# A change to a kernel

A Trainium2 kernel in raw Bass. Each change is traced through the code before it is run; then its result is given, and at the end why.

## The inputs

From the reference program:

~~~python
D_MODEL = 1024
BATCH = 1
SEQ = 1024
DEPTH = 1
DEC_BATCH = 8
DEC_SEQ = 8
PAST_LEN = 256
PAGE_SIZE = 128
N_MEM = 256
A_HEADS = 4
A_QK_DIM = 64
A_V_DIM = 128
A_WIDTH = A_HEADS * A_V_DIM
G_HEADS = 4
G_K_DIM = 64
G_V_DIM = 128
G_WIDTH = G_HEADS * G_V_DIM
G_GATE_RANK = 16
G_GATE_TAU = 16.0
M_HEADS = 4
M_DIM = 128
M_WIDTH = M_HEADS * M_DIM
BRANCH_WIDTH = 512
N_BRANCH = 3
Q_BLOCK = 128
GLA_CHUNK = 64
EPS = 1e-6
IN_SIZES = (A_HEADS * 2 * A_QK_DIM, A_HEADS * 2 * A_QK_DIM, A_WIDTH, A_WIDTH,
            G_HEADS * G_K_DIM, G_HEADS * G_K_DIM, G_WIDTH, G_WIDTH, G_GATE_RANK,
            M_WIDTH, M_WIDTH, N_BRANCH * D_MODEL)
IN_COLS = sum(IN_SIZES)
kernel_name = "hybrid_diffattn_gla_memory_decode_step"
_drawn_inputs = setup_inputs
def setup_inputs(seed: int = 0) -> dict:
    key = jax.random.key(seed)
    ks = jax.random.split(key, 32)
    f32 = jnp.float32
    n_pages = PAST_LEN // PAGE_SIZE
    used = DEC_BATCH * n_pages
    n_pool = used + max(1, used // 4)
    nrm = lambda k, shape, s: jax.random.normal(k, shape, f32) * s
    gain = lambda k, shape: 1.0 + 0.02 * jax.random.normal(k, shape, f32)
    page_table = jax.random.permutation(ks[0], n_pool)[:used].reshape(DEC_BATCH, n_pages).astype(jnp.int32)
    return {
        "x_prompt": nrm(ks[1], (BATCH, SEQ, D_MODEL), 1.0),
        "x_sample": nrm(ks[2], (DEC_BATCH, DEC_SEQ, D_MODEL), 1.0),
        "cache_k_a": nrm(ks[3], (DEPTH, n_pool, PAGE_SIZE, A_HEADS, 2 * A_QK_DIM), 1.0),
        "cache_v_a": nrm(ks[4], (DEPTH, n_pool, PAGE_SIZE, A_HEADS, A_V_DIM), 1.0),
        "page_table": page_table,
        "state_gla": nrm(ks[5], (DEPTH, DEC_BATCH, G_HEADS, G_K_DIM, G_V_DIM), 0.3),
        "cache_mem_k": nrm(ks[6], (DEPTH, DEC_BATCH, N_MEM, M_HEADS, M_DIM), 1.0),
        "cache_mem_v": nrm(ks[7], (DEPTH, DEC_BATCH, N_MEM, M_HEADS, M_DIM), 1.0),
        "mem_prompt": nrm(ks[8], (BATCH, N_MEM, D_MODEL), 1.0),
        "norm_x": gain(ks[9], (DEPTH, D_MODEL)),
        "w_in": nrm(ks[10], (DEPTH, D_MODEL, IN_COLS), D_MODEL ** -0.5),
        "g_qa": gain(ks[11], (DEPTH, A_QK_DIM)),
        "g_ka": gain(ks[12], (DEPTH, A_QK_DIM)),
        "lam": nrm(ks[13], (DEPTH, 4, A_QK_DIM), 0.1),
        "g_oa": gain(ks[14], (DEPTH, A_V_DIM)),
        "w_a2": nrm(ks[15], (DEPTH, G_GATE_RANK, G_HEADS * G_K_DIM), G_GATE_RANK ** -0.5),
        "b_a": nrm(ks[16], (DEPTH, G_HEADS * G_K_DIM), 0.1),
        "g_ob": gain(ks[17], (DEPTH, G_V_DIM)),
        "g_qm": gain(ks[18], (DEPTH, M_DIM)),
        "g_km": gain(ks[19], (DEPTH, M_DIM)),
        "norm_mem": gain(ks[20], (DEPTH, D_MODEL)),
        "w_mkv": nrm(ks[21], (DEPTH, D_MODEL, 2 * M_WIDTH), D_MODEL ** -0.5),
        "w_branch": nrm(ks[22], (DEPTH, N_BRANCH, BRANCH_WIDTH, D_MODEL), BRANCH_WIDTH ** -0.5),
        "w_o": nrm(ks[23], (DEPTH, D_MODEL, D_MODEL), D_MODEL ** -0.5),
    }
def setup_inputs(seed=0):
    import zlib
    import numpy as np
    out = dict(_drawn_inputs(seed))
    spreads = {}
    factors = {'g_qa': 8.0,
     'g_ka': 3.108,
     'lam': 8.0,
     'g_oa': 8.0,
     'g_ob': 8.0,
     'g_qm': 8.0,
     'g_km': 2.905,
     'norm_mem': 2.928}
    for name, (base, spread) in spreads.items():
        noise = np.random.default_rng([zlib.crc32(name.encode()), seed]).standard_normal(out[name].shape)
        drawn = base * np.exp(spread * noise) if base else spread * noise
        out[name] = __import__('jax').numpy.asarray(drawn.astype(out[name].dtype))
    for name, factor in factors.items():
        out[name] = (out[name] * factor).astype(out[name].dtype)
    return out
~~~

## The kernel

This version passes the check below. Parts that the changes do not touch are left out, as marked.

~~~python
import math
from contextlib import ExitStack
import numpy as np
import concourse.bass as bass
from concourse import mybir
F32 = mybir.dt.float32
I32 = mybir.dt.int32
ALU = mybir.AluOpType
ACT = mybir.ActivationFunctionType
AX = mybir.AxisListType
P = 128
D = 1024
KD = D // P
NP_TOK, NS_TOK = 1024, 64
# ... lines 15 to 17 left out
W = 512
# ... lines 19 to 72 left out
    jobs, stage = [], {}
    def add(name, some):
        stage[name] = range(len(jobs), len(jobs) + len(some))
        jobs.extend(some)
    add("X", [("rows", k, t) for t in range(NMEM // P) for k in ("mk", "mv")]
        + [("rows", k, r) for r in range(PT + 1) for k in ("q", "k", "v")])
    add("A", [("cols", "az", f, c) for c in range(3) for f in range(KW)]
        + [("cols", k, f, c) for k in ("gq", "gk") for f in range(2) for c in range(3)])
    add("R", [("cols", "gr", 0, c) for c in range(3)])
    add("V", [("rows", "gv", r) for r in range(PT + 1)])
    add("Z", [("cols", "gz", f, c) for f in range(KW) for c in range(3)])
    pairs = lambda br: [(k, br, f, c) for f in range(KD) for c in range(3) for k in ("gate", "up")]
    add("PA", pairs(0))
    add("MZ", [("cols", "mz", f, c) for f in range(KW) for c in range(3)])
    add("Q", [("rows", "mq", r) for r in range(PT + 1)])
    add("PB", pairs(1))
    add("PM", pairs(2))
    add("O", [("out", r, j) for r in range(PT + 1) for j in range(2)])
    return jobs, stage
JOBS, STAGE = heavy_jobs()
NORMED = {"mk": 128, "q": 64, "k": 64, "mq": 128}
NJ = [n for n, j in enumerate(JOBS) if j[0] == "rows" and j[1] in NORMED]
KJ = [n for n in NJ if JOBS[n][1] in ("k", "mk")]
ZJ = [n for n, j in enumerate(JOBS) if j[0] == "gate" or (j[0] == "cols" and j[1] in ("az", "gz", "mz"))]
def ring_loads():
    first, last = {}, {}
    for n, j in enumerate(JOBS):
        if j[0] == "cols":
            key = (j[1], j[2] // 2)
        elif j[0] in ("gate", "up"):
            key = ("pair", j[1], j[2])
        else:
            continue
        first.setdefault(key, n)
        last[key] = n
    return [(key, last[key]) for key in first]
LOADS = ring_loads()
LOAD_OF = {key: i for i, (key, _) in enumerate(LOADS)}
STEPS_A = H * PT + NB
COPY_AT = {min(H * (k + 1) + 1, H * PT): k for k in range(PT)}
MEAN_AT = {u + 1: k for u, k in COPY_AT.items()}
def heavy_A(u):
    js = STAGE["A"]
# ... lines 116 to 122 stand in the diff
        if u <= H * PT:
            uses += [("a", u - 1, g) for g, _ in groups_A(u - 1)]
        else:
            uses.append(("s", u - 1 - H * PT))
        if u in MEAN_AT:
            uses.append(("mean", MEAN_AT[u]))
    uses.append(("mean", PT))
    for r in range(PT + 1):
        uses += [("kd", r), ("mean", PT + 1 + r)]
    uses += [("norm", n) for n in NJ if n not in STAGE["X"]]
    for i in range(PT):
        uses += [("m", i, 0), ("m", i, 1)]
# ... lines 135 to 140 stand in the diff
ROWS_TILE = lambda r: P if r < PT else NS_TOK
def parts_before(seq, n):
    return sum(1 for x in seq if x < n)
def hybrid_step(nc, x_prompt, x_sample, cache_k, cache_v, page_table, state_gla, mem_k, mem_v,
                mem_prompt, norm_x, w_in, g_qa, g_ka, lam, g_oa, w_a2, b_a, g_ob, g_qm, g_km,
                norm_mem, w_mkv, w_branch, w_o, tab,
                y_prompt, y_sample, ka_prompt, va_prompt, ka_sample, va_sample,
                gla_prompt, gla_sample, mk_prompt, mv_prompt):
    ctx = ExitStack()
    def sb(name, shape, dt=F32):
        return ctx.enter_context(nc.sbuf_tensor(name, shape, dt))
    def sem(name):
        return ctx.enter_context(nc.semaphore(name))
    xs = x_sample.rearrange("b q d -> (b q) d")
    NMT = NMEM // P
    TILES = [(mem_prompt[0, t * P:(t + 1) * P, :], P) for t in range(NMT)] + \
            [(x_prompt[0, t * P:(t + 1) * P, :], P) for t in range(PT)] + [(xs, NS_TOK)]
    NT = len(TILES)
    with ctx:
        arena = sb("arena", [P, 51672])
        def at(off, shape):
            n = int(np.prod(shape))
            v = arena[:, off:off + n]
            if len(shape) == 1:
                return v
            names = "abcd"[:len(shape)]
            return v.rearrange(f"p ({' '.join(names)}) -> p {' '.join(names)}",
                               **{c: s for c, s in zip(names, shape)})
        hT = at(0, [KD, T])
        qT, kT, vA = at(8704, [H, T]), at(13056, [H, T]), at(17408, [9, W])
        w_mem, hT_mem = at(8704, [KD, 2 * W]), at(17408, [KD, NMEM])
        wX = [at(22016 + 4096 * i, [KD, W]) for i in range(3)]
        merged = at(8704, [KD, T])
        w_gv = at(8704, [KD, W])
        azT, gzT = at(22016, [KW, T]), at(26368, [KW, T])
        alibi = at(26368, [H, NP_TOK])
        gqT, gkT = at(30720, [2, T]), at(30720 + 2176, [2, T])
        mqT, mzT = at(30720, [H, T]), at(17408, [KW, T])
        gv = at(17408, [9, W])
        ring = [at(35072 + 2048 * i, [2048]) for i in range(2)]
        mkT, mv = at(39168, [H, NMEM]), at(39168 + 1024, [2, W])
        SCR = 41216
        x_in = [at(SCR + 1024 * i, [D]) for i in range(2)]
# ... lines 184 to 186 left out
        S = [at(SCR + 2048 * i, [2, NP_TOK]) for i in range(2)]
        aT = [at(SCR + 4096 + 1024 * i, [NP_TOK]) for i in range(2)]
# ... lines 189 to 247 left out
        HV = [ctx.enter_context(nc.psum_tensor(f"heavy{i}", [P, W], F32)) for i in range(2)]
        TR = ctx.enter_context(nc.psum_tensor("transposed", [P, W], F32))
# ... lines 250 to 256 left out
        consts_in, consts_ready = sem("consts_in"), sem("consts_ready")
        x_loaded = [sem("x_loaded0"), sem("x_loaded1")]
        root_done, xn_done, xt_full, xt_done = (sem(k) for k in ("root_done", "xn_done", "xt_full", "xt_done"))
        sq_done, gsum_done, groot_done, nrm_done = (sem(k) for k in ("sq_done", "gsum_done", "groot_done", "nrm_done"))
        tr_full, tr_free = sem("tr_full"), sem("tr_free")
        rows_out = [sem("rows_out0"), sem("rows_out1")]
        out_done = sem("out_done")
        tanh_done = sem("tanh_done")
        dve_step, act_step = sem("dve_step"), sem("act_step")
        alibi_in, alibi_ready = sem("alibi_in"), sem("alibi_ready")
        sc_full, sc_read, nmx_ready, p_ready, a_ready = (sem(k) for k in ("sc_full", "sc_read", "nmx_ready", "p_ready", "a_ready"))
        pv_done = sem("pv_done")
        qpad_zero, qpad_ready, new_keys = sem("qpad_zero"), sem("qpad_ready"), sem("new_keys")
        tabs_in, pt_in = sem("tabs_in"), sem("pt_in")
        k_in, v_in = [sem("k_in0"), sem("k_in1")], [sem("v_in0"), sem("v_in1")]
        ktr_full, kts_copied = [sem("ktr_full0"), sem("ktr_full1")], [sem("kts_copied0"), sem("kts_copied1")]
        ss_full, ss_read = sem("ss_full"), sem("ss_read")
        gw_in, lg_full, lg_read, lsig_done, bb_ready = (sem(k) for k in ("gw_in", "lg_full", "lg_read", "lsig_done", "bb_ready"))
        gd_in, gd_exp, kd_ready, kdz_ready, u_full, st_ready = (sem(k) for k in ("gd_in", "gd_exp", "kd_ready", "kdz_ready", "u_full", "st_ready"))
        lv_in, lv_exp, lv_ready, at_full, masked, att_ready = (sem(k) for k in ("lv_in", "lv_exp", "lv_ready", "at_full", "masked", "att_ready"))
        st_in, st_out = [sem(f"st_in{i}") for i in range(3)], [sem(f"st_out{i}") for i in range(3)]
        vb_done, st_zero, bst_ready, bu_full = sem("vb_done"), sem("st_zero"), sem("bst_ready"), sem("bu_full")
        madd_done = sem("madd_done")
        m_full, m_max, m_exp, m_ready, om_full, mt_done = (sem(k) for k in ("m_full", "m_max", "m_exp", "m_ready", "om_full", "mt_done"))
        qm_zero, qm_ready, ms_full = sem("qm_zero"), sem("qm_ready"), sem("ms_full")
        km_in, vm_in = [sem("km_in0"), sem("km_in1")], [sem("vm_in0"), sem("vm_in1")]
        mtr_full, mts_copied = [sem("mtr_full0"), sem("mtr_full1")], [sem("mts_copied0"), sem("mts_copied1")]
        xr_in, y_out = [sem("xr_in0"), sem("xr_in1")], [sem("y_out0"), sem("y_out1")]
        lam_exp, lam_ready = sem("lam_exp"), sem("lam_ready")
        o_full, o_free, osq_done, oroot_done, tail_done = (sem(k) for k in ("o_full", "o_free", "osq_done", "oroot_done", "tail_done"))
        def hv_wait_full(eng, n):
            eng.wait_ge(hv_full[n % 2], n // 2 + 1)
        def hv_wait_free(eng, n):
            eng.wait_ge(hv_free[n % 2], n // 2 + 1)
        def bc(ap, k):
            return ap.unsqueeze(2).to_broadcast([ap.shape[0], ap.shape[1], k])
        def norm_wait(eng, n):
            if JOBS[n][1] in ("k", "mk"):
                eng.wait_ge(nrm_done, KJ.index(n) + 1)
            else:
                hv_wait_free(eng, n)
        def nrm_of(n):
            return (nrmM if JOBS[n][1] == "mq" else nrm)[NJ.index(n) % 2]
        def tanh_reader(n):
# ... lines 301 to 306 stand in the diff
            kind, r = JOBS[n][1], JOBS[n][2]
            dst = {"mk": mkT, "q": qT, "k": kT, "mq": mqT}[kind]
            rows = P if kind == "mk" else ROWS_TILE(r)
            return dst[:, :, r * P:r * P + rows], rows
        def rows_of(r, prompt, sample):
            if r < PT:
                return prompt[0, 0, r * P:(r + 1) * P].rearrange("t h d -> t (h d)")
            return sample[0].rearrange("b q h d -> (b q) (h d)")
        def tail_of(k):
            r = k % (PT + 1)
            n = ROWS_TILE(r)
            return n, (azT if k <= PT else gzT)[:, :, r * P:r * P + n]
        def o_view(ap, n):
            return ap[:, 0:H * n].rearrange("p (h t) -> p h t", h=H)
        ROWS_OUT = [16 * sum(1 for n in KJ if NJ.index(n) % 2 == i) for i in range(2)]
        ROWS_OUT_V = 16 * sum(1 for n in STAGE["X"] if JOBS[n][1] in ("v", "mv"))
        NU = H * PT
        block = ctx.enter_context(nc.Block())
        @block.gpsimd
        def _(pool):
            for n in STAGE["X"]:
                _, kind, r = JOBS[n]
                if kind in ("k", "mk"):
                    pool.wait_ge(nrm_done, KJ.index(n) + 1)
                    dst = (rows_of(r, ka_prompt, ka_sample) if kind == "k" else
                           mk_prompt[0, 0, r * P:(r + 1) * P].rearrange("t h d -> t (h d)"))
                    rows = P if kind == "mk" else ROWS_TILE(r)
                    pool.dma_start(dst, nrm_of(n)[0:rows, :]).then_inc(rows_out[NJ.index(n) % 2], 16)
                elif kind in ("v", "mv"):
                    hv_wait_free(pool, n)
                    if kind == "v":
                        dst, src = rows_of(r, va_prompt, va_sample), vA[0:ROWS_TILE(r), r, :]
                    else:
                        dst, src = mv_prompt[0, 0, r * P:(r + 1) * P].rearrange("t h d -> t (h d)"), mv[:, r, :]
                    pool.dma_start(dst, src).then_inc(out_done, 16)
            pool.memset(qpadA, 0.0).then_inc(qpad_zero, 1)
            pool.wait_ge(qpad_zero, 1)
            pool.wait_ge(tr_free, TRN["norm", STAGE["X"][-3]] + 1)
            for c in range(2):
                for h in range(H):
                    x = 16 * h + 8 * c
                    if c or h:
                        pool.wait_ge(qpad_ready, H * c + h)
# ... lines 350 to 353 left out
            pool.wait_ge(tr_free, TRN["norm", STAGE["X"][-2]] + 1)
# ... lines 355 to 367 left out
            pool.wait_ge(tr_free, TRN["norm", STAGE["Q"][-1]] + 1)
# ... lines 369 to 392 left out
        def _(sp):
# ... lines 394 to 442 left out
            sp.wait_ge(tr_free, len(NJ) - (PT + 1))
# ... lines 444 to 525 left out
        def _(pe):
            def tr_begin(*use):
                if TRN[use]:
                    pe.wait_ge(tr_free, TRN[use])
# ... lines 530 to 532 left out
            def heavy(n):
                job = JOBS[n]
                bank = HV[n % 2]
                hv_begin(n)
                if job[0] == "rows":
# ... lines 538 to 548 left out
                    for k in range(KD):
                        last = nc.tensor.matmul(bank[0:rows, :], src[:, k, r * P:r * P + rows],
                                                w[:, k, :], start=(k == 0), stop=(k == KD - 1))
                elif job[0] == "out":
# ... lines 553 to 556 left out
                    for k in range(KD):
                        last = nc.tensor.matmul(bank[0:rows, :], merged[:, k, r * P:r * P + rows],
                                                w_out[:, k, j * W:(j + 1) * W], start=(k == 0), stop=(k == KD - 1))
                else:
# ... lines 561 to 578 left out
                        pe.wait_ge(*((tail_done, PT + 1), (tail_done, 2 * (PT + 1)), (mt_done, PT + 1))[kind])
                    for k in range(kb):
                        last = nc.tensor.matmul(bank[0:m, 0:cw], w[:, k, :], src[:, k, c0:c0 + cw],
                                                start=(k == 0), stop=(k == kb - 1))
                last.then_inc(hv_full[n % 2], 1)
            def x_transposes(t):
                rows = TILES[t][1]
                pe.wait_ge(xn_done, t + 1)
                for j in range(2):
                    if t >= 1:
                        pe.wait_ge(xt_done, 2 * (t - 1) + j + 1)
                    for k in range(4):
                        last = nc.tensor.transpose(sc_all[:, j, k * P:k * P + rows],
                                                   xn[0:rows, (4 * j + k) * P:(4 * j + k + 1) * P],
                                                   ident[0:rows, 0:rows])
                    last.then_inc(xt_full, 1)
            def norm_transposes(n):
                _, rows = norm_dest(n)
                norm_wait(pe, n)
                tr_begin("norm", n)
                for h in range(H):
                    last = nc.tensor.transpose(TR[:, h * P:h * P + rows], nrm_of(n)[0:rows, h * P:(h + 1) * P],
                                               ident[0:rows, 0:rows])
                last.then_inc(tr_full, 1)
            x_transposes(0)
            for n in STAGE["X"]:
                kind, r = JOBS[n][1], JOBS[n][2]
                heavy(n)
                if kind in ("mk", "q") and (t := r + (0 if kind == "mk" else NMT)) + 1 < NT:
                    x_transposes(t + 1)
                if n - 1 in NJ:
                    norm_transposes(n - 1)
            def scores(u):
                i, h = u // H, u % H
                nk = (i + 1) * P
                for c in range(2):
                    if u:
                        pe.wait_ge(sc_read, 2 * (u - 1) + c + 1)
                    for j in range(0, nk, W):
                        w = min(W, nk - j)
                        last = nc.tensor.matmul(sc_all[:, 2 * c + j // W, 0:w],
                                                qT[64 * c:64 * c + 64, h, i * P:(i + 1) * P],
                                                kT[64 * c:64 * c + 64, h, j:j + w], start=True, stop=True)
# ... lines 622 to 630 stand in the diff
                i, h = u // H, u % H
# ... lines 632 to 638 stand in the diff
                last.then_inc(pv_done, 1)
            def page_transposes(b, kp, kin, n_in):
                pe.wait_ge(kin[b % 2], n_in * (b // 2 + 1))
                for g in range(2):
                    if b:
                        pe.wait_ge(kts_copied[g], b)
                    for h in range(H):
                        last = nc.tensor.transpose(sc_all[:, g, h * P:(h + 1) * P],
                                                   kp[b % 2][:, g, h * P:(h + 1) * P], ident[:, :])
                    last.then_inc(ktr_full[g], 1)
            def sample_scores(b):
                if b == 0:
                    pe.wait_ge(qpad_ready, 2 * H)
                    pe.wait_ge(new_keys, 2)
                else:
                    pe.wait_ge(ss_read, b)
                for g in range(2):
                    pe.wait_ge(kts_copied[g], b + 1)
                for h in range(H):
                    last = nc.tensor.matmul(sc_all[0:64, 2, 0:NSK], qpadA[:, h, b, :], kTsA[b % 2][:, h, :],
                                            start=(h == 0), stop=(h == H - 1))
                last.then_inc(ss_full, 1)
            def sample_weights(b):
                pe.wait_ge(a_ready, NU + b + 1)
                tr_begin("s", b)
                for j in range(3):
                    m = min(P, NSK - j * P)
                    last = nc.tensor.matmul(TR[0:m, 32 * j:32 * j + 32], Ps[b % 2][0:64, j * P:j * P + m],
                                            comb_t[0:64, :], start=True, stop=True)
                last.then_inc(tr_full, 1)
            def sample_values(b):
                if b == 0:
                    pe.wait_ge(o_free, PT)
                pe.wait_ge(tr_free, TRN["s", b] + 1)
                pe.wait_ge(v_in[b % 2], 32 * (b // 2 + 1))
                for h in range(H):
                    for j in range(3):
                        m = min(P, NSK - j * P)
                        v = vpage[b % 2][:, j, h * P:(h + 1) * P] if j < 2 else vA[0:m, PT, h * P:(h + 1) * P]
                        last = nc.tensor.matmul(OB[:, h * NS_TOK + QB * b:h * NS_TOK + QB * (b + 1)], v,
                                                aTs[b % 2][0:m, j, QB * h:QB * (h + 1)],
                                                start=(j == 0), stop=(j == 2))
                last.then_inc(pv_done, 1)
            def tail_mean(k):
                n, _ = tail_of(k)
                pe.wait_ge(osq_done, k + 1)
                tr_begin("mean", k)
                nc.tensor.matmul(TR[:, 0:H * n], meanm[:, :], sq[:, 0:H * n], start=True, stop=True)\
                    .then_inc(tr_full, 1)
            pe.wait_ge(tr_free, TRN["norm", STAGE["X"][-2]] + 1)
            hv_wait_free(pe, STAGE["X"][-1])
            for u in range(STEPS_A + 1):
                jobs = heavy_A(u) if u < STEPS_A else []
                if u < NU:
                    scores(u)
                if 2 <= u <= NU:
                    values(u - 2)
                if u == NU:
                    pe.wait_ge(sc_read, 2 * NU)
                    page_transposes(0, kpage, k_in, 32)
                elif NU < u < STEPS_A:
                    sample_scores(u - NU)
# ... lines 701 to 716 stand in the diff
                    sample_scores(0)
                    page_transposes(1, kpage, k_in, 32)
                if u in MEAN_AT:
                    tail_mean(MEAN_AT[u])
            heavy(STAGE["R"][0])
            tail_mean(PT)
            heavy(STAGE["R"][1])
            heavy(STAGE["R"][2])
            heavy(STAGE["V"][0])
            pe.wait_ge(gw_in, 32)
            for c, (c0, cw) in enumerate(CH):
                hv_wait_free(pe, STAGE["R"][c])
                for k in range(2):
                    x = 2 * c + k
                    if x >= 4:
                        pe.wait_ge(lg_read, x - 3)
                    nc.tensor.matmul(sc_all[:, x % 4, 0:cw], wa2[0:16, k * P:(k + 1) * P], gr[0:16, c0:c0 + cw],
                                     start=True, stop=True).then_inc(lg_full, 1)
            for n in list(STAGE["V"])[1:] + list(STAGE["Z"]):
                heavy(n)
            def decayed_transposed(r):
                n = ROWS_TILE(r)
                pe.wait_ge(kd_ready, r + 1)
                tr_begin("kd", r)
                for k in range(2):
                    last = nc.tensor.transpose(TR[0:n, k * P:(k + 1) * P], kd[:, k, 0:n], ident[:, :])
                last.then_inc(tr_full, 1)
            def level(r, lc):
                n, x = ROWS_TILE(r), lc % 2
                pe.wait_ge(lv_ready, lc + 1)
                if lc >= 2:
                    pe.wait_ge(masked, lc - 1)
                for k in range(2):
                    last = nc.tensor.matmul(sc_all[0:n, x, 2 * n * k:2 * n * (k + 1)], kz[x][:, k, 0:n],
                                            qz[x][:, :, k, 0:n], start=True, stop=True)
                last.then_inc(at_full, 1)
            def updates(r, j, count, done, full):
                n = ROWS_TILE(r)
                pe.wait_ge(kdz_ready, count + 1)
                for k in range(2):
                    last = nc.tensor.matmul(sc_all[:, 2 + j, 256 * k:256 * (k + 1)], kdz[j][0:n, k, :],
                                            gv[0:n, r, 256 * k:256 * (k + 1)], start=True, stop=True)
                last.then_inc(full, 1)
# ... lines 760 to 819 left out
            for n in list(STAGE["MZ"])[1:]:
                heavy(n)
            norm_jobs_Q()
            def m_scores(i):
                b0 = 2 * (i % 2)
                if i >= 2:
                    pe.wait_ge(m_exp, i - 1)
                for h in range(H):
                    last = nc.tensor.matmul(sc_all[:, b0 + h // 2, NMEM * (h % 2):NMEM * (h % 2 + 1)],
                                            mqT[:, h, i * P:(i + 1) * P], mkT[:, h, :], start=True, stop=True)
                last.then_inc(m_full, 1)
            def m_transposed(i, g):
                tr_begin("m", i, g)
                for x in range(4):
                    h, kb = 2 * g + x // 2, x % 2
                    last = nc.tensor.transpose(TR[:, x * P:(x + 1) * P], Pm[:, h, kb * P:(kb + 1) * P], ident[:, :])
                last.then_inc(tr_full, 1)
            def m_values(i):
# ... lines 838 to 841 left out
                for h in range(H):
                    pe.wait_ge(tr_free, TRN["m", i, h // 2] + 1)
# ... lines 844 to 867 left out
            def m_sample_values(b):
                if b == 0:
                    pe.wait_ge(mt_done, PT)
                pe.wait_ge(tr_free, TRN["ms", b] + 1)
# ... lines 872 to 879 left out
            pe.wait_ge(tr_free, TRN["norm", STAGE["Q"][-1]] + 1)
# ... lines 881 to 893 left out
            for b in range(NB):
# ... lines 895 to 900 left out
                tr_begin("ms", b)
                for kb in range(2):
                    last = nc.tensor.transpose(TR[:, 32 * kb:32 * kb + 32], PsM[0:32, kb * P:(kb + 1) * P],
# ... lines 904 to 911 left out
        def _(act):
# ... lines 913 to 917 left out
            def tr_wait(*use):
                act.wait_ge(tr_full, TRN[use] + 1)
            def heavy(n):
                job = JOBS[n]
                bank = HV[n % 2]
                if job[0] == "rows":
                    _, kind, r = job
                    rows = P if kind in ("mk", "mv") else ROWS_TILE(r)
                    hv_wait_full(act, n)
                    if kind in NORMED:
                        m, g = NJ.index(n), W // NORMED[kind]
                        if m:
                            act.wait_ge(gsum_done, m)
                        nc.scalar.activation(sq[0:rows, :], bank[0:rows, :], ACT.Square).then_inc(sq_done, 1)
                        act.wait_ge(gsum_done, m + 1)
                        nc.scalar.activation(gstat[0:rows, 1, 0:g], gstat[0:rows, 0, 0:g], ACT.Sqrt,
                                             bias=eps[0:rows, :], scale=float(g) / W).then_inc(groot_done, 1)
                    else:
                        dst = {"v": vA, "mv": mv, "gv": gv}[kind][0:rows, r, :]
                        nc.scalar.copy(dst, bank[0:rows, :]).then_inc(hv_free[n % 2], 1)
                elif job[0] == "out":
                    return
                else:
                    _, kind, f, c = job
                    c0, cw = CH[c]
                    if job[0] == "up":
                        return
                    hv_wait_full(act, n)
                    if n in ZJ:
                        m = ZJ.index(n)
                        if m >= 2:
                            hv_wait_free(act, tanh_reader(ZJ[m - 2]))
                        out = nc.scalar.activation(tanh[m % 2][:, 0:cw], bank[:, 0:cw], ACT.Tanh, scale=0.5)
                        out.then_inc(hv_free[n % 2] if job[0] == "gate" else tanh_done, 1)
                    elif kind == "gr":
                        nc.scalar.copy(gr[0:16, c0:c0 + cw], bank[0:16, 0:cw]).then_inc(hv_free[n % 2], 1)
                    else:
                        dst, s = (gqT, 0.125) if kind == "gq" else (gkT, 1.0)
                        nc.scalar.mul(dst[:, f, c0:c0 + cw], bank[:, 0:cw], s).then_inc(hv_free[n % 2], 1)
# ... lines 957 to 961 left out
                settle(nc.scalar.activation(junk[0:n, :], x_in[t % 2][0:n, :], ACT.Square,
                                            accum_out=rstat[0:n, 0:1]))
                nc.scalar.activation(rstat[0:n, 1:2], rstat[0:n, 0:1], ACT.Sqrt, bias=eps[0:n, :],
                                     scale=1.0 / D).then_inc(root_done, 1)
            def norm_evict(n):
                dst, rows = norm_dest(n)
                tr_wait("norm", n)
                src = TR[:, :].rearrange("p (h t) -> p h t", h=H)[:, :, 0:rows]
                g = {"q": GQA, "mq": GQM}.get(JOBS[n][1])
                if g is None:
                    nc.scalar.copy(dst, src).then_inc(tr_free, 1)
                else:
                    nc.scalar.activation(dst, src, ACT.Copy, scale=gcol[:, g:g + 1]).then_inc(tr_free, 1)
            act.wait_ge(consts_ready, 1)
            row_stat(0)
            for n in STAGE["X"]:
                kind, r = JOBS[n][1], JOBS[n][2]
                if kind in ("mk", "q") and (t := r + (0 if kind == "mk" else NMT)) + 1 < NT:
                    row_stat(t + 1)
                heavy(n)
                if n - 1 in NJ:
                    norm_evict(n - 1)
            def tail_square(k):
                n, _ = tail_of(k)
                act.wait_ge(o_free, k + 1)
                if k:
                    act.wait_ge(tr_full, TRN["mean", k - 1] + 1)
                nc.scalar.activation(sq[:, 0:H * n], og[:, 0:H * n], ACT.Square).then_inc(osq_done, 1)
            def tail_root(k):
                n, _ = tail_of(k)
                tr_wait("mean", k)
                if k:
                    act.wait_ge(tail_done, k)
                nc.scalar.activation(rs_t[:, 0:H * n], TR[:, 0:H * n], ACT.Sqrt, bias=eps[:, :]).then_inc(tr_free, 1)
            def exps(u):
                nk = (u // H + 1) * P
                act.wait_ge(nmx_ready, u + 1)
                for c in range(2):
                    last = nc.scalar.activation(S[u % 2][:, c, 0:nk], S[u % 2][:, c, 0:nk], ACT.Exp,
                                                bias=nmx[:, c:c + 1], accum_out=psum_r[:, c:c + 1])
                last.then_inc(p_ready, 1)
            def weights_evict(u, g):
                b0, b1 = groups_A(u)[g]
# ... lines 1005 to 1011 stand in the diff
                    .then_inc(kts_copied[g], 1)
            def sample_exp(b):
                act.wait_ge(nmx_ready, NU + b + 1)
                nc.scalar.activation(Ps[b % 2][0:64, :], Ps[b % 2][0:64, :], ACT.Exp, bias=nmx[0:64, 0:1],
                                     accum_out=psum_r[0:64, 0:1]).then_inc(p_ready, 1)
            def sample_evict(b):
                tr_wait("s", b)
                if b >= 2:
                    act.wait_ge(pv_done, NU + b - 1)
                nc.scalar.copy(aTs[b % 2][:, 0:2, :], TR[:, 0:64].rearrange("p (j n) -> p j n", j=2))
                nc.scalar.copy(aTs[b % 2][0:64, 2, :], TR[0:64, 64:96]).then_inc(tr_free, 1)
            nc.scalar.activation(lam_sum[:, 2:4], lam_sum[:, 0:2], ACT.Exp).then_inc(lam_exp, 1)
            for i in range(2):
                act.wait_ge(rows_out[i], ROWS_OUT[i])
            for u in range(STEPS_A + 1):
                jobs = heavy_A(u) if u < STEPS_A else []
                if 1 <= u <= NU:
# ... lines 1029 to 1035 stand in the diff
                    if u - NU + 1 < NB:
                        if u - NU + 1 >= 2:
# ... lines 1038 to 1049 stand in the diff
                    sample_exp(0)
                if u in COPY_AT:
                    tail_square(COPY_AT[u])
                if u in MEAN_AT:
                    tail_root(MEAN_AT[u])
            tail_square(PT)
            act.wait_ge(out_done, ROWS_OUT_V)
            act.wait_ge(pv_done, NU + NB)
            heavy(STAGE["R"][0])
            tail_root(PT)
            for n in [*list(STAGE["R"])[1:], *list(STAGE["V"])[:2]]:
                heavy(n)
            act.wait_ge(lg_read, 6)
            settle(nc.scalar.activation(lsig, lsig, ACT.Abs))
            settle(nc.scalar.activation(lsig, lsig, ACT.Exp, scale=-1.0))
            nc.scalar.activation(lsig, lsig, ACT.Ln, bias=1.0).then_inc(lsig_done, 1)
            for n in [*list(STAGE["V"])[2:], *STAGE["Z"]]:
                heavy(n)
            def decays(r):
                n, L = ROWS_TILE(r), (GC if r < PT else QB)
                b = bb[:, :, r * P:r * P + n]
                act.wait_ge(gd_in, r + 1)
                if r:
                    act.wait_ge(st_ready, 2 * r)
                nc.scalar.activation(edel[:, :, 0:n], edel[:, :, 0:n], ACT.Exp, scale=1.0 / 16)
                nc.scalar.activation(dlt[:, :, 0:n], b, ACT.Exp, scale=1.0 / 16)
                nc.scalar.activation(dec[:, :, 0:n // L], b.rearrange("p k (c l) -> p k c l", l=L)[:, :, :, L - 1],
                                     ACT.Exp, scale=1.0 / 16).then_inc(gd_exp, 1)
            def decayed_evict(r):
                n = ROWS_TILE(r)
                tr_wait("kd", r)
                if r:
                    act.wait_ge(kdz_ready, 2 * r)
                nc.scalar.copy(kdt[0:n, :], TR[0:n, 0:256]).then_inc(tr_free, 1)
            def level_exps(r, lc):
                n = ROWS_TILE(r)
                act.wait_ge(lv_in, lc + 1)
                nc.scalar.activation(dk[:, :, 0:n], dk[:, :, 0:n], ACT.Exp, scale=-1.0 / 16)
                nc.scalar.activation(dq[:, :, 0:n], dq[:, :, 0:n], ACT.Exp, scale=1.0 / 16).then_inc(lv_exp, 1)
            level_exps(0, 0)
            decays(0)
            for r in range(PT):
                jobs = STAGE["PA"][5 * r:5 * r + 5]
                heavy(jobs[0])
# ... lines 1094 to 1114 left out
            for n in list(STAGE["MZ"])[1:]:
# ... lines 1116 to 1121 left out
            def m_exps(i):
                act.wait_ge(m_max, i + 1)
                if i:
                    act.wait_ge(tr_full, TRN["m", i - 1, 1] + 1)
                b0 = 2 * (i % 2)
                for h in range(H):
                    last = nc.scalar.activation(Pm[:, h, :], sc_all[:, b0 + h // 2, NMEM * (h % 2):NMEM * (h % 2 + 1)],
                                                ACT.Exp, bias=nmx[:, h:h + 1], accum_out=psum_r[:, h:h + 1])
                last.then_inc(m_exp, 1)
            def m_evict(i, g):
# ... lines 1132 to 1134 left out
                nc.scalar.copy(PmT[:, 4 * g:4 * g + 4, :], TR[:, :].rearrange("p (x t) -> p x t", x=4)).then_inc(tr_free, 1)
# ... lines 1136 to 1145 left out
            for b in range(NB):
# ... lines 1147 to 1150 left out
                nc.scalar.copy(kTsM[:, :, P:2 * P], sc_all[:, 1, :].rearrange("p (h t) -> p h t", h=H))\
# ... lines 1152 to 1154 left out
                if b:
                    act.wait_ge(tr_full, TRN["ms", b - 1] + 1)
# ... lines 1157 to 1162 left out
                nc.scalar.copy(aTsM, TR[:, 0:64].rearrange("p (k n) -> p k n", k=2)).then_inc(tr_free, 1)
# ... lines 1164 to 1167 left out
        def _(dve):
# ... lines 1169 to 1173 left out
            def heavy(n):
                job = JOBS[n]
                bank = HV[n % 2]
                if job[0] == "rows":
# ... lines 1178 to 1189 left out
                    if m >= 2:
                        dve.wait_ge(tr_full, TRN["norm", NJ[m - 2]] + 1)
                        if NJ[m - 2] in KJ:
                            dve.wait_ge(rows_out[m % 2], 16 * sum(1 for x in KJ if x < n and NJ.index(x) % 2 == m % 2))
                    nc.vector.tensor_tensor(out=dst, in0=bank[0:rows, :].rearrange("p (g d) -> p g d", g=g),
# ... lines 1195 to 1201 left out
                elif job[0] == "cols":
# ... lines 1203 to 1208 left out
                    nc.vector.scalar_tensor_tensor(out=z_of(kind)[:, f, c0:c0 + cw], in0=tanh[m % 2][:, 0:cw],
                                                   scalar=1.0, in1=bank[:, 0:cw], op0=ALU.add, op1=ALU.mult)\
                        .then_inc(hv_free[n % 2], 1)
                elif job[0] == "up":
# ... lines 1213 to 1224 left out
                    nc.vector.scalar_tensor_tensor(out=out, in0=tanh[m % 2][:, 0:cw], scalar=1.0,
                                                   in1=bank[:, 0:cw], op0=ALU.add, op1=ALU.mult)                        .then_inc(hv_free[n % 2], 1)
                elif job[0] == "out":
# ... lines 1228 to 1234 left out
                    nc.vector.tensor_tensor(out=y_row[r % 2][0:rows, j * W:(j + 1) * W], in0=bank[0:rows, :],
# ... lines 1236 to 1274 left out
            def o_ready(k):
                if k <= PT:
                    dve.wait_ge(pv_done, H * (k + 1) if k < PT else NU + NB)
                elif k <= 2 * PT:
# ... lines 1279 to 1287 left out
            def tail_final(k, heads):
# ... lines 1289 to 1292 left out
                if h0 == 0:
                    dve.wait_ge(tr_free, TRN["mean", k] + 1)
# ... lines 1295 to 1307 left out
            def softmax_head(u):
                i, h = u // H, u % H
                nk = (i + 1) * P
                if u >= 2:
                    dve.wait_ge(tr_full, TRN["a", u - 2, groups_A(u - 2)[-1][0]] + 1)
# ... lines 1313 to 1332 left out
            def sample_head(b):
                P_ = Ps[b % 2]
                if b >= 2:
                    dve.wait_ge(tr_full, TRN["s", b - 2] + 1)
# ... lines 1337 to 1367 left out
            for u in range(STEPS_A + 1):
# ... lines 1369 to 1371 left out
                elif u == NU:
                    page_evict(0, kTsA[0], 0)
                elif u < STEPS_A:
# ... lines 1375 to 1381 left out
                elif NU < u < STEPS_A:
# ... lines 1383 to 1421 left out
            def decay_apply(r):
                n, L, b, q, kk = tile_views(r)
                dve.wait_ge(gd_exp, r + 1)
                if r:
                    dve.wait_ge(tr_full, TRN["kd", r - 1] + 1)
# ... lines 1427 to 1478 left out
            def state_step(new, old, c, bank, done):
                for k in range(2):
                    for x in range(2):
                        p = slice(64 * x, 64 * x + 64)
                        last = nc.vector.scalar_tensor_tensor(
                            out=new[p, k, :], in0=old[p, k, :], scalar=dec[p, k, c:c + 1],
                            in1=sc_all[p, bank, 256 * k + P * x:256 * k + P * (x + 1)], op0=ALU.mult, op1=ALU.add)
# ... lines 1486 to 1492 left out
            for r in range(PT):
# ... lines 1494 to 1499 left out
                dve.wait_ge(tr_free, TRN["kd", r] + 1)
# ... lines 1501 to 1529 left out
            dve.wait_ge(tr_free, TRN["kd", r] + 1)
# ... lines 1531 to 1544 left out
            for n in list(STAGE["MZ"])[1:] + list(STAGE["Q"]):
# ... lines 1546 to 1620 left out
~~~

## The check

Each version is built for the chip and then run in the instruction-level simulator with its race detector on. The run must end, and the outputs must be finite and agree with the reference within bounds. A version can fail by a data race, a semaphore race, a deadlock, NaN or inf, wrong values, a read of memory that it has not written, or a refusal by the build. The simulator fills memory that was never written with NaN and refuses most reads of bytes that still belong to an earlier tile. The race detector takes semaphore waits and drains, with what follows from them, as order. Queue order serves between TensorE's matmuls and transposes, except in the row-tile case below; on another engine it does not order a compute instruction's write after an earlier compute instruction's read, whatever the distance. It also counts as data races, when nothing orders them, two engines on one PSUM bank and 32-partition quadrant, reads included; two matmuls from different row tiles of one tiling mode into one bank and quadrant; and two Pool instructions in which different Q7 cores both read or both write the same 16 partitions, the cores being counted from each operand's start partition. A wait on an engine's compute instruction covers its earlier compute instructions. Most reads of SBUF or PSUM bytes last written under another tensor's name are refused, padding included.

## Change 1, to the kernel above

~~~diff
--- before.py
+++ after.py
@@ -116,7 +116,7 @@
     return [js[x] for x in range(len(js) * min(u, 34) // 34, len(js) * min(u + 1, 34) // 34)]
 def groups_A(u):
     nb = u // H + 1
-    return [(g, min(g + 4, nb)) for g in range(0, nb, 4)]
+    return [(g, min(g + 2, nb)) for g in range(0, nb, 2)]
 def transposed_uses():
     uses = [("norm", n) for n in NJ if n in STAGE["X"]]
     for u in range(1, STEPS_A + 1):
@@ -135,6 +135,10 @@
     uses += [("ms", b) for b in range(NB)]
     return {key: i for i, key in enumerate(uses)}
 TRN = transposed_uses()
+TR_USES = list(TRN)
+def half_free(u, b):
+    i = TRN["a", u, b]
+    return int(i > 0 and TR_USES[i - 1][0] == "a")
 LEVELS = [(16, 7, 0), (32, 15, 1), (64, 31, 2)]
 LEVELS_S = [(QB, 3, 3)]
 N_CONSTS = len(SMALL) + 11
@@ -301,6 +305,9 @@
             return n if JOBS[n][0] == "cols" else n + 1
         def slot_count(i):
             return 16 * sum(2 if LOADS[x][0][0] == "pair" else 1 for x in range(i % 2, i + 1, 2))
+        def tr_half(u, b):
+            x = TRN["a", u, b] % 2
+            return TR[:, 2 * P * x:2 * P * (x + 1)]
         def z_of(kind):
             return {"az": azT, "gz": gzT, "mz": mzT}[kind]
         def norm_dest(n):
@@ -622,9 +629,10 @@
                     last.then_inc(sc_full, 1)
             def weights_transposed(u, g):
                 b0, b1 = groups_A(u)[g]
-                tr_begin("a", u, b0)
+                pe.wait_ge(tr_free, TRN["a", u, b0] - half_free(u, b0))
+                bank = tr_half(u, b0)
                 for b in range(b0, b1):
-                    last = nc.tensor.transpose(TR[:, (b - b0) * P:(b - b0 + 1) * P],
+                    last = nc.tensor.transpose(bank[:, (b - b0) * P:(b - b0 + 1) * P],
                                                S[u % 2][:, 0, b * P:(b + 1) * P], ident[:, :])
                 last.then_inc(tr_full, 1)
             def values(u):
@@ -632,7 +640,7 @@
                 if h == 0 and i:
                     pe.wait_ge(o_free, i)
                 for b in range(i + 1):
-                    if b % 4 == 0:
+                    if b % 2 == 0:
                         pe.wait_ge(tr_free, TRN["a", u, b] + 1)
                     last = nc.tensor.matmul(OB[:, h * P:(h + 1) * P], vA[:, b, h * P:(h + 1) * P],
                                             aT[u % 2][:, b * P:(b + 1) * P], start=(b == 0), stop=(b == i))
@@ -701,16 +709,17 @@
                     if u - NU + 1 < NB:
                         page_transposes(u - NU + 1, kpage, k_in, 32)
                 if 1 <= u <= NU:
+                    for n in jobs:
+                        heavy(n)
                     pe.wait_ge(a_ready, u)
-                    weights_transposed(u - 1, 0)
-                for n in jobs:
-                    heavy(n)
-                if 1 <= u <= NU:
-                    if len(groups_A(u - 1)) > 1:
-                        weights_transposed(u - 1, 1)
+                    for g in range(len(groups_A(u - 1))):
+                        weights_transposed(u - 1, g)
                     if u == NU:
                         values(u - 1)
-                elif u > NU:
+                else:
+                    for n in jobs:
+                        heavy(n)
+                if u > NU:
                     sample_weights(u - 1 - NU)
                     sample_values(u - 1 - NU)
                 if u == NU:
@@ -1005,7 +1014,7 @@
                 tr_wait("a", u, b0)
                 if u >= 2:
                     act.wait_ge(pv_done, u - 1)
-                nc.scalar.copy(aT[u % 2][:, b0 * P:b1 * P], TR[:, 0:(b1 - b0) * P]).then_inc(tr_free, 1)
+                nc.scalar.copy(aT[u % 2][:, b0 * P:b1 * P], tr_half(u, b0)[:, 0:(b1 - b0) * P]).then_inc(tr_free, 1)
             def page_evict(b, dst, g):
                 act.wait_ge(ktr_full[g], b + 1)
                 nc.scalar.copy(dst[:, :, g * P:(g + 1) * P], sc_all[:, g, :].rearrange("p (h t) -> p h t", h=H))\
@@ -1029,7 +1038,10 @@
                     if u == NU:
                         act.wait_ge(sc_read, 2 * NU)
                         page_evict(0, kTsA[0], 1)
-                    weights_evict(u - 1, 0)
+                    for n in jobs:
+                        heavy(n)
+                    for g in range(len(groups_A(u - 1))):
+                        weights_evict(u - 1, g)
                 if u < NU:
                     exps(u)
                 elif NU < u < STEPS_A:
@@ -1038,12 +1050,10 @@
                             act.wait_ge(ss_full, u - NU)
                         page_evict(u - NU + 1, kTsA[(u - NU + 1) % 2], 1)
                     sample_exp(u - NU)
-                for n in jobs:
-                    heavy(n)
-                if 1 <= u <= NU:
-                    if len(groups_A(u - 1)) > 1:
-                        weights_evict(u - 1, 1)
-                elif u > NU:
+                if u == 0 or u > NU:
+                    for n in jobs:
+                        heavy(n)
+                if u > NU:
                     sample_evict(u - 1 - NU)
                 if u == NU:
                     page_evict(1, kTsA[1], 1)
~~~

### Trace

1. The hunks, in order.
- `groups_A`: groups of 2 key blocks instead of 4; more `("a", u, g)` keys in `TRN`, so later indices shift.
- `TR_USES`, `half_free(u, b)`: 1 when the preceding use of `TR` is also of kind "a".
- `tr_half(u, b0)`: columns 0:256 or 256:512 of `TR`, chosen by the parity of the `TRN` index.
- PE `weights_transposed`: `tr_begin` becomes `pe.wait_ge(tr_free, TRN["a", u, b0] - half_free(u, b0))`; the output goes to the half.
- PE `values`: the `tr_free` wait comes every 2 blocks.
- PE loop A: heavy jobs move before `a_ready` and before all transposes.
- ACT `weights_evict`: reads `tr_half(u, b0)`.
- ACT loop A: for 1 ≤ u ≤ NU, heavy jobs and all evictions come before `exps(u)`.
- ACT loop A, later part: heavy jobs only for u = 0 or u > NU.

2. Constants. The definitions of H, PT and NB are left out. The printed shapes and the reference point to H = 4, PT = 8, NB = 8, so NU = 32 and STEPS_A = 40. `COPY_AT` has keys 5, 9, ..., 29, 32, and `MEAN_AT` has keys 6, 10, ..., 30, 33.

3. Placement of `TR`. It is `nc.psum_tensor("transposed", [P, W], F32)` with W = 512, which is 2 KiB per partition. The Trainium skill, page "PSUM — Partial Sum Buffer", gives a bank as 2 KiB per partition, and states that two engines on one bank and quadrant collide even at different addresses. The passing code writes `TR[:, 0:H * n]` with n = 128 in one matmul (`tail_mean`), and one matmul output fits one bank, so `TR` is exactly one bank. Both halves of `tr_half` lie in that bank, on all 128 partitions.

4. `TRN` indices. Stage X holds mk0, mv0, mk1, mv1, then q, k, v for 9 row tiles. The normed jobs are 2 + 18 = 20, with indices 0 to 19. Loop A then gives:
- ("a",0,0) = 20, ("a",1,0) = 21, ("a",2,0) = 22, ("a",3,0) = 23
- ("a",4,0) = 24, ("a",5,0) = 25, ("mean",0) = 26
- ("a",6,0) = 27, ("a",7,0) = 28
- ("a",8,0) = 29, ("a",8,2) = 30, since `groups_A(8)` = [(0,2),(2,3)]

Keys stay valid for all users. `values` looks up b = 0, 2, 4, 6, which are group starts. `softmax_head` uses `groups_A(u - 2)[-1][0]`, also a group start. The largest group, 2 blocks of 128 columns, fills a 256-column half exactly.

5. Use 20. The preceding use is "norm", so `half_free` = 0 and PE waits `tr_free >= 20`, the full old wait. Nothing overlaps on `TR`.

6. Use 21, written at PE step u = 2. The wait is `tr_free >= 20`, which does not cover the eviction of use 20. Is it ordered some other way? At the top of step 2 PE runs `values(0)` (`if 2 <= u <= NU: values(u - 2)`), which waits `tr_free >= TRN["a",0,0] + 1` = 21. That count is posted by the ACT copy out of `TR` for use 20, and the transposes of use 21 follow on the PE queue. In general, `values(u - 2)` at step u waits for the eviction of the last group of u − 2 before the first group of u − 1 is transposed. First groups are therefore ordered after that eviction for every u from 2 on. Steps 1 to 8 have single groups only and are clean.

7. Second groups, first met at PE step u = 9. The loop `for g in range(len(groups_A(u - 1))): weights_transposed(u - 1, g)` issues:
- g = 0: use 29, wait `tr_free >= 28` (already 29 through `values(7)`), two transposes into columns 256:512, then `tr_full` reaches 30.
- g = 1: use 30, `half_free` = 1, wait `tr_free >= 29`, already met, one transpose into columns 0:128, then `tr_full` reaches 31.

On ACT, `weights_evict(8, 0)` waits `tr_full >= 30` and `pv_done >= 7`, then runs `nc.scalar.copy(aT[0][:, 0:256], tr_half(8, 0)[:, 0:256])`, which reads columns 256:512.

Does the read precede the write of use 30? That would need PE to wait `tr_free >= 30`, and it waits only for 29. No other PE instruction stands between the two groups. Does the write precede the read? That would need ACT to wait `tr_full >= 31`. ACT's earlier waits in step 9 are `hv_full` for heavy jobs that PE now issues before the transposes, `hv_free` for an earlier heavy job, and `pv_done >= 7`, which comes from `values(6)`. In step 8, `exps(8)` waited on `nmx_ready`, which DVE posts before `a_ready` reaches 9. None of these reaches use 30.

A TensorE write and a ScalarE read thus touch the same bank, in all four quadrants, with no order between them. The check counts two engines on one bank and quadrant as a data race, reads included.

8. Later trips. At u − 1 = 16 the groups are (0,2), (2,4), (4,5). The third group reuses the first group's half and waits for that group's eviction, so equal addresses are ordered. It remains unordered against the eviction of the second group. At u − 1 = 31 there are four groups, and three such unordered pairs. The bank conflict repeats in every step from 9 to 32.

9. Does the reorder deadlock before step 9? At step u, PE runs `scores(u)`, `values(u-2)`, heavy jobs, the `a_ready >= u` wait, then transposes. ACT runs heavy jobs, evictions of u − 1, then `exps(u)`. `a_ready >= u` follows from `exps(u-1)`, which ACT issued in step u − 1. `values(u-2)` needs evictions from ACT's step u − 1. ACT's heavy jobs need `hv_full` from PE's jobs of the same step, now issued before the transposes that ACT's evictions need, so both engines agree on the order. Stage A has 24 jobs over 34 steps, at most one per step, alternating `HV` banks. A bank is freed by a job at least two jobs back, finished by ACT or DVE in an earlier step. `hv_begin` and DVE's loop A are left out. The printed waits show no cycle.

10. `tail_mean` after the groups. `tr_begin("mean", k)` waits for the full index, so all evictions precede the whole-bank write. The "a" use after it has `half_free` = 0 and waits for `tail_root`. The copy `aT[u % 2]` keeps its `pv_done >= u - 1` guard. The counts on `tr_full` and `tr_free` remain one per use, in `TRN` order on PE and ACT. The line `sp.wait_ge(tr_free, len(NJ) - (PT + 1))` evaluates to 29 − 9 = 20, unchanged. No space is added, and each half is written by PE before ACT reads it.

11. Weighing. Steps 1 to 8 of loop A are ordered, by the wait inside `values` or by the full `tr_free` wait. No printed line gives a deadlock or a refusal by the build. At step 9 the transpose of use 30 and the eviction of use 29 share the single bank of `TR` with no semaphore path either way, whatever the schedule. The forecast is a failure by a PSUM bank conflict, reported as a data race.

Verdict before the run: it fails with a data race (chance of passing: 3 in 100).

### Result

The version failed with a data race.

~~~text
PsumBankConflict: PSUM bank conflict (core 0): Activation READ(transposed) and the earlier PE WRITE(transposed) both use PSUM bank 6, partitions 0-31, and nothing orders them: the earlier instruction is PE instruction #520 and engine Activation is only synchronized with PE instructions through #519.
Prior Instruction I-1541 :  PE Matmult wait:S[tr_free]>=29 out=[dt.float32@transposed_set:[[512, 128], [1, 128]]] in=[dt.float32@t_ident_set:[[128, 128], [1, 128]], dt.float32@arena_set+41472:[[51672, 128], [1, 128]]] start_tensor_calc=True stop_tensor_calc=True is_transpose=True tile_size=(128, 128) tile_position=(0, 0)  update:S[tr_full]++1
Current Instruction I-5686 : ACT TensorCopy wait:S[pv_done]>=7 out=[dt.float32@arena_set+45312:[[51672, 128], [1, 256]]] in=[dt.float32@transposed_set+256:[[512, 128], [1, 256]]]  update:S[tr_free]++1
~~~

## Why change 1 failed

Another version passed the same check. Against the failing version (the hunks that bear on the fault; 2 others are left out):

~~~diff
--- before.py
+++ after.py
@@ -116,7 +116,7 @@
     return [js[x] for x in range(len(js) * min(u, 34) // 34, len(js) * min(u + 1, 34) // 34)]
 def groups_A(u):
     nb = u // H + 1
-    return [(g, min(g + 2, nb)) for g in range(0, nb, 2)]
+    return [(g, min(g + 4, nb)) for g in range(0, nb, 4)]
 def transposed_uses():
     uses = [("norm", n) for n in NJ if n in STAGE["X"]]
     for u in range(1, STEPS_A + 1):
@@ -135,10 +135,6 @@
     uses += [("ms", b) for b in range(NB)]
     return {key: i for i, key in enumerate(uses)}
 TRN = transposed_uses()
-TR_USES = list(TRN)
-def half_free(u, b):
-    i = TRN["a", u, b]
-    return int(i > 0 and TR_USES[i - 1][0] == "a")
 LEVELS = [(16, 7, 0), (32, 15, 1), (64, 31, 2)]
 LEVELS_S = [(QB, 3, 3)]
 N_CONSTS = len(SMALL) + 11
@@ -305,9 +301,6 @@
             return n if JOBS[n][0] == "cols" else n + 1
         def slot_count(i):
             return 16 * sum(2 if LOADS[x][0][0] == "pair" else 1 for x in range(i % 2, i + 1, 2))
-        def tr_half(u, b):
-            x = TRN["a", u, b] % 2
-            return TR[:, 2 * P * x:2 * P * (x + 1)]
         def z_of(kind):
             return {"az": azT, "gz": gzT, "mz": mzT}[kind]
         def norm_dest(n):
@@ -629,10 +622,9 @@
                     last.then_inc(sc_full, 1)
             def weights_transposed(u, g):
                 b0, b1 = groups_A(u)[g]
-                pe.wait_ge(tr_free, TRN["a", u, b0] - half_free(u, b0))
-                bank = tr_half(u, b0)
+                tr_begin("a", u, b0)
                 for b in range(b0, b1):
-                    last = nc.tensor.transpose(bank[:, (b - b0) * P:(b - b0 + 1) * P],
+                    last = nc.tensor.transpose(TR[:, (b - b0) * P:(b - b0 + 1) * P],
                                                S[u % 2][:, 0, b * P:(b + 1) * P], ident[:, :])
                 last.then_inc(tr_full, 1)
             def values(u):
@@ -640,7 +632,7 @@
                 if h == 0 and i:
                     pe.wait_ge(o_free, i)
                 for b in range(i + 1):
-                    if b % 2 == 0:
+                    if b % 4 == 0:
                         pe.wait_ge(tr_free, TRN["a", u, b] + 1)
                     last = nc.tensor.matmul(OB[:, h * P:(h + 1) * P], vA[:, b, h * P:(h + 1) * P],
                                             aT[u % 2][:, b * P:(b + 1) * P], start=(b == 0), stop=(b == i))
@@ -1014,7 +1008,7 @@
                 tr_wait("a", u, b0)
                 if u >= 2:
                     act.wait_ge(pv_done, u - 1)
-                nc.scalar.copy(aT[u % 2][:, b0 * P:b1 * P], tr_half(u, b0)[:, 0:(b1 - b0) * P]).then_inc(tr_free, 1)
+                nc.scalar.copy(aT[u % 2][:, b0 * P:b1 * P], TR[:, 0:(b1 - b0) * P]).then_inc(tr_free, 1)
             def page_evict(b, dst, g):
                 act.wait_ge(ktr_full[g], b + 1)
                 nc.scalar.copy(dst[:, :, g * P:(g + 1) * P], sc_all[:, g, :].rearrange("p (h t) -> p h t", h=H))\
~~~

`TR` is `[P, W]` fp32 with W = 512, one 2 KiB bank, so both halves of `tr_half` lie in bank 6. At u = 9, `groups_A(8)` is [(0,2),(2,3)], uses 29 and 30. Use 30 has `half_free` = 1, so its transpose into columns 0:128 (I-1541) waits only `tr_free>=29`, not for the eviction of use 29. That eviction (I-5686, `transposed_set+256`, 256 columns) waits `tr_full` 30, posted by the preceding PE instruction, and `pv_done>=7`. Neither instruction is ordered before the other. The rule, applied in the message and stated in the Trainium skill, page "PSUM — Partial Sum Buffer", is that two engines may not use one bank and quadrant at once, even at disjoint columns.

The passing version restores `tr_begin("a", u, b0)`, so each transpose group waits for the eviction of the previous use; that same wait protected `TR` in the original kernel. It drops `half_free` and `tr_half`, returns to groups of 4 with the matching `b % 4` wait in `values`, and reads `TR[:, 0:(b1 - b0) * P]`. This cures the fault: PE and ACT take turns on the bank.

A chip would be harmed too (not run): the same page says such an overlap raises `PSUM_COLLISION` and colliding reads mostly return wrong data.

The trace in hindsight. Step 7 decided it, resting on step 3 (one bank) and the indices of step 4. The message confirms the pair: the PE wait `tr_free>=29` with 128 columns at offset 0, and the ACT read at +256 with `pv_done>=7`. Step 2 inferred H = 4, PT = 8 and NB = 8 from left-out lines; the waits 29 and 7 agree with H and PT. Step 9 could not see `hv_begin` or DVE's loop A; the run reached the pair at u = 9 without a deadlock, which settles that doubt up to there. The repeated conflicts of step 8, at u = 10 to 32, are not shown by the run.

To carry over. When a PSUM tensor is split into halves to double-buffer and a wait is loosened by one, compute the bytes per partition: halves within one 2 KiB bank on the same quadrants still collide between TensorE and the evicting engine. Trace the first loop trip in which two groups follow each other with no other wait between them.
